# A change to a kernel

A Trainium2 kernel in raw Bass. Each change is traced through the code before it is run; then its result is given, and at the end why.

## The inputs

From the reference program:

~~~python
D_MODEL = 1024
BATCH = 1
SEQ = 2048
DEPTH = 1
CHUNK = 64
PLE_DIM = 256
CONV_DIM = 512
CONV_WIDTH = 31
N_HEADS = 8
N_KV_HEADS = 2
HEAD_DIM = 64
ATTN_DIM = N_HEADS * HEAD_DIM
KV_DIM = N_KV_HEADS * HEAD_DIM
GROUP = N_HEADS // N_KV_HEADS
WINDOW = 128
WINDOW_CHUNKS = WINDOW // CHUNK
ROPE_THETA = 10000.0
D_FF = 2816
FFN_CONV_WIDTH = 3
N_BRANCHES = 2
EPS = 1e-6
IN_DIM = 2 * CONV_DIM + ATTN_DIM + 2 * KV_DIM + N_BRANCHES * D_MODEL
kernel_name = "hybrid_conformer_swa_sink_gated_block"
_drawn_inputs = setup_inputs
def setup_inputs(seed: int = 0) -> dict:
    key = jax.random.key(seed)
    ks = jax.random.split(key, 24)
    L, D = DEPTH, D_MODEL
    gain = lambda k, n: 1.0 + _normal(k, (L, n), 0.05)
    return {
        "x": _normal(ks[0], (BATCH, SEQ, D), 1.0),
        "p": _normal(ks[1], (DEPTH, BATCH, SEQ, PLE_DIM), 1.0),
        "positions": (jnp.arange(SEQ, dtype=jnp.int32)[None, :]
                      + jax.random.randint(ks[2], (BATCH, 1), 0, 1024, dtype=jnp.int32)),
        "g_pre_mix": gain(ks[3], D),
        "w_in": _normal(ks[4], (L, D, IN_DIM), D ** -0.5),
        "conv_dw_w": _normal(ks[5], (L, CONV_WIDTH, CONV_DIM), CONV_WIDTH ** -0.5),
        "conv_dw_b": _normal(ks[6], (L, CONV_DIM), 0.02),
        "conv_ln_g": gain(ks[7], CONV_DIM),
        "conv_ln_b": _normal(ks[8], (L, CONV_DIM), 0.02),
        "w_conv_out": _normal(ks[9], (L, CONV_DIM, D), CONV_DIM ** -0.5),
        "attn_sinks": _normal(ks[10], (L, N_HEADS), 1.0),
        "w_attn_out": _normal(ks[11], (L, ATTN_DIM, D), ATTN_DIM ** -0.5),
        "w_out": _normal(ks[12], (L, D, D), D ** -0.5),
        "g_post_mix": gain(ks[13], D),
        "g_pre_ffn": gain(ks[14], D),
        "w_up": _normal(ks[15], (L, D, 2 * D_FF), D ** -0.5),
        "ffn_dw_w": _normal(ks[16], (L, FFN_CONV_WIDTH, D_FF), FFN_CONV_WIDTH ** -0.5),
        "ffn_dw_b": _normal(ks[17], (L, D_FF), 0.02),
        "w_down": _normal(ks[18], (L, D_FF, D), D_FF ** -0.5),
        "g_post_ffn": gain(ks[19], D),
        "w_ple": _normal(ks[20], (L, PLE_DIM, D), PLE_DIM ** -0.5),
        "w_ple_gate": _normal(ks[21], (L, D, D), D ** -0.5),
    }
def setup_inputs(seed=0):
    import zlib
    import numpy as np
    out = dict(_drawn_inputs(seed))
    spreads = {}
    factors = {'conv_ln_b': 3.695, 'attn_sinks': 8.0, 'ffn_dw_b': 5.066}
    for name, (base, spread) in spreads.items():
        noise = np.random.default_rng([zlib.crc32(name.encode()), seed]).standard_normal(out[name].shape)
        drawn = base * np.exp(spread * noise) if base else spread * noise
        out[name] = __import__('jax').numpy.asarray(drawn.astype(out[name].dtype))
    for name, factor in factors.items():
        out[name] = (out[name] * factor).astype(out[name].dtype)
    return out
~~~

## The kernel

This version passes the check below. Parts that the changes do not touch are left out, as marked.

~~~python
from contextlib import ExitStack
import numpy as np
import concourse.bass as bass
from concourse import mybir
F32 = mybir.dt.float32
F32R = mybir.dt.float32r
I32 = mybir.dt.int32
ALU = mybir.AluOpType
ACT = mybir.ActivationFunctionType
AX = mybir.AxisListType
ds = bass.ds
P = 128
D = 1024
SEQ = 2048
T = 512
CHUNKS = SEQ // T
TT = T // P
KD_ = D // P
CONV = 512
NC = CONV // P
TAPS = 31
HALO = TAPS - 1
EARLY = 15
LATE = TAPS - EARLY
HEADS = 8
HD = 64
PAIRS = HEADS // 2
# ... lines 28 to 30 left out
NF = FF // P
FB = (0, 8, 16, NF)
# ... lines 33 to 36 left out
SCALE = HD ** -0.5
SLOTS = 3
B_GLU = 0
B_QKV = B_GLU + 2 * NC
B_GA = B_QKV + PAIRS + 2
B_MRG = B_GA + KD_
B_WO = B_MRG + 2 * KD_
B_UP = [0, 0, 0]
# ... lines 45 to 48 left out
    B_UP[_q], B_DN[_q] = _at, _at + 2 * _n
# ... lines 50 to 53 left out
assert NB == 122
# ... lines 55 to 64 stand in the diff
        if c + 1 < CHUNKS:
            order += [(c + 1, b) for b in range(B_QKV, B_GA)]
# ... lines 67 to 93 left out
LN, POST, PRE, PF = range(4)
def norm_order():
    order = [("x", 0), (LN, 0)]
# ... lines 97 to 105 left out
SUM_AT = {key: n for n, key in enumerate(key for key in norm_order() if key[0] != "x")}
# ... lines 107 to 117 left out
def build_kernel(nc, x, p, positions, weights, columns, identity, split_weights, out):
    with ExitStack() as ctx:
        top = [(nc.sbuf_base + 63) // 64 * 64]
        def region(nbytes):
            at = top[0]
            top[0] += (nbytes + 63) // 64 * 64
            assert top[0] <= nc.sbuf_usable_end, top[0]
            return at
        def sb(name, shape, dt, at=None):
            n = 4 * int(np.prod(shape[1:]))
            return nc.alloc_sbuf_tensor_at(name, shape, dt, offset=region(n) if at is None else at)
        K = 1024
        w_hi = sb("w_hi", [P, SLOTS, 8, P], F32R)
        at = region(SLOTS * 4 * K)
        w_lo = sb("w_lo", [P, SLOTS, 8, P], F32R, at)
        w_stage = sb("w_stage", [P, SLOTS, 8, P], F32, at)
        u_hi = sb("u_hi", [P, KD_, T], F32R)
        u_lo = sb("u_lo", [P, KD_, T], F32R)
        at = region(32 * K)
        ca_hi = sb("ca_hi", [P, KD_, T], F32R, at)
        ca_lo = sb("ca_lo", [P, KD_, T], F32R, at + 16 * K)
# ... lines 139 to 141 left out
        at = region(32 * K)
        y_hi = sb("y_hi", [P, KD_, T], F32R, at)
        y_lo = sb("y_lo", [P, KD_, T], F32R, at + 16 * K)
        o_rows = sb("o_rows", [P, KD_, T], F32, at + 16 * K)
        h = sb("h", [P, KD_, T], F32)
        at = region(16 * K)
        gate_a = sb("gate_a", [P, KD_, T], F32, at)
        acc = sb("acc", [P, KD_, T], F32, at)
        o_last = sb("o_last", [P, KD_, T], F32, at)
        at = region(4 * (NC * (HALO + T) + NC * T))
        conv_in = sb("conv_in", [P, NC, HALO + T], F32, at)
        conv_acc = sb("conv_acc", [P, NC, T], F32, at + 4 * NC * (HALO + T))
        rows_u = sb("rows_u", [P, TT, D], F32, at)
# ... lines 155 to 158 left out
        ffn_et = sb("ffn_et", [P, NF], F32)
# ... lines 160 to 166 stand in the diff
        g_act = sb("g_act", [P, 2, T], F32, at + 4 * K)
        gate_b = sb("gate_b", [P, 2, T], F32, at)
        part_a = sb("part_a", [P, 2, T], F32, at + 4 * K)
        at = region(4 * K)
# ... lines 171 to 173 left out
        at = region(4 * K)
# ... lines 175 to 180 left out
        at = region(4 * K)
        rope_b = sb("rope_b", [P, 2, T], F32, at)
        probT = sb("probT", [P, 2, PAIRS, P], F32, at)
        y_tmp = sb("y_tmp", [P, 2, T], F32, at)
        ple_t = sb("ple_t", [P, 2, T], F32, at)
        at = region(6 * K)
# ... lines 187 to 192 left out
        at = region(4 * K)
# ... lines 194 to 207 left out
        n_r = sb("n_r", [P, TT], F32)
# ... lines 209 to 215 left out
        s_rec = sb("s_rec", [P, 2, PAIRS], F32)
# ... lines 217 to 223 stand in the diff
        SC = 0
        PV = 6
        OT = 4
        GB_BANK, CV_BANK, AT_BANK = (0, 2), (1, 3), (4, 5)
        WO_BANK = 0, 2, 6, 7, 1, 3, 4, 5
        UP_BANK = (0, 2), (1, 3), (4, 5)
        DN_BANK = 4, 5
        PT_BANK = 4
        PG_BANK = 2, 1, 3, 0, 4, 5, 6, 7
        def column(name, i=0):
            first, n = COLS[name]
            return col[:, first + i:first + i + 1]
# ... lines 236 to 242 left out
        def sem(name):
            return ctx.enter_context(nc.semaphore(name))
        def up_block(t):
            q = t // 8
            return B_UP[q] + 2 * (t - FB[q])
        def up_bank(t):
# ... lines 249 to 254 stand in the diff
            return acc[:, j] if c + 1 < CHUNKS else ple_last[:, j]
        def dn_done(q, j):
            return B_DN[q] + ((FB[q + 1] - FB[q]) * (j + 1) - 1) // 8
        def up_done(t, half):
            return up_block(1) + 1 if t < 2 else up_block(t) + half
# ... lines 260 to 268 left out
        x_squared, x_scaled, xu_done, xh_done, xh_out, u_hi_ready, u_lo_ready = map(
            sem, ("x_squared", "x_scaled", "xu_done", "xh_done", "xh_out", "u_hi_ready", "u_lo_ready"))
        root_ready, norm_step, diag_ready, bc_ready = map(sem, ("root_ready", "norm_step", "diag_ready", "bc_ready"))
        sq_ready, ss_added, ss_zeroed, ssum_done = map(sem, ("sq_ready", "ss_added", "ss_zeroed", "ssum_done"))
        trig_step, trig_ready, trig_done = map(sem, ("trig_step", "trig_ready", "trig_done"))
        glu_sig, glu_done, halo_in, halo_out, conv_tap = map(sem, ("glu_sig", "glu_done", "halo_in", "halo_out", "conv_tap"))
        rope_swapped, rope_step, rope_done, k_halo, v_out, vt_done, v_step, v_ready = map(
            sem, ("rope_swapped", "rope_step", "rope_done", "k_halo", "v_out", "vt_done", "v_step", "v_ready"))
        q_diag_ready, q_zeroed, v_cur_ready, qk_done, sm_step, sm_ready, exp_done, pn_step, pn_ready, t_done, pt_ready, \
            pv_done, ao_hi, ao_lo, gate_a_ready = map(sem, (
                "q_diag_ready", "q_zeroed", "v_cur_ready", "qk_done", "sm_step", "sm_ready", "exp_done", "pn_step", "pn_ready",
                "t_done", "pt_ready", "pv_done", "ao_hi", "ao_lo", "gate_a_ready"))
        ln_summed, mean_ready, ln_centred, ln_scaled, silu_ready, c_hi, c_lo = map(
            sem, ("ln_summed", "mean_ready", "ln_centred", "ln_scaled", "silu_ready", "c_hi", "c_lo"))
# ... lines 283 to 288 stand in the diff
        dn_first, dn_acc, p_turned, p_hi, p_lo = map(sem, ("dn_first", "dn_acc", "p_turned", "p_hi", "p_lo"))
        h3_step, h3_mid, h3_hi, h3_lo, ple_done, ple_out, ple_sig, ple_mul, out_ready, ot_done, os_out = map(
# ... lines 291 to 294 left out
        def _(sp):
            sp.dma_start(col[:, :], columns).then_inc(const_loaded, 16)
            sp.dma_start(ident[:, :], identity).then_inc(const_loaded, 16)
            def load_rows_u(c, t):
                sp.dma_start(rows_u[:, t], x[ds(c * T + t * P, P), :]).then_inc(x_loaded[t], 16)
# ... lines 300 to 328 left out
            for n in range(len(ORDER)):
# ... lines 330 to 338 stand in the diff
                if b == B_UP[0] + SLOTS + 3:
                    sp.wait_ge(u2_lo, c * KD_ + KD_)
# ... lines 341 to 357 left out
        def _(act):
# ... lines 359 to 361 left out
            def done(c, b):
                act.wait_ge(block_done, PLACE[c, b] + 1)
# ... lines 364 to 369 left out
            def sum_root(kind, c, count):
                act.wait_ge(ssum_done, SUM_AT[kind, c] + 1)
                root(ps[:, SMALL, 0:TT], count)
            def x_norm(c):
                for t in range(TT):
                    act.wait_ge(x_loaded[t], (c + 1) * 16)
                    copy(junk[:, :], rows_u[:, t], ACT.Square, accum_out=x_ss[:, t:t + 1]).then_inc(x_squared, 1)
                    act.wait_ge(x_squared, c * TT + t + 1)
# ... lines 378 to 384 stand in the diff
                if j >= 2:
                    act.wait_ge(glu_done, c * NC + j - 1)
# ... lines 387 to 400 left out
            def value_out(c):
                done(c, B_QKV + PAIRS + 1)
                copy(v_feat[:, :], ps[:, V_BANK], ACT.Copy).then_inc(v_out, 1)
# ... lines 404 to 426 left out
            def store_rows(c, f, staged):
                act.wait_ge(os_out, c * KD_ + f + 1)
                act.dma_start(out[ds(c * T, T), P * f:P * f + P].rearrange("(t p) d -> p t d", p=P),
                              four(staged[:, f])).then_inc(out_stored, 16)
# ... lines 431 to 460 left out
            def gate_b_tile(c, j):
                done(c, GB_BLOCK[j])
                if j >= 2:
                    act.wait_ge(merged, c * KD_ + j - 1)
                copy(gate_b[:, j % 2], ps[:, GB_BANK[j % 2]], ACT.Sigmoid).then_inc(gate_b_ready, 1)
# ... lines 466 to 488 left out
            def mid_square(c, j):
                act.wait_ge(h_mid, c * KD_ + j + 1)
                square(PRE, c, j, h[:, j], j % 2)
# ... lines 492 to 500 stand in the diff
                copy(g_act[:, t % 2], g_conv[:, t % 2], ACT.Gelu_apprx_tanh).then_inc(gelu_ready, 1)
                act.wait_ge(ft_ready, item)
                copy(f_hi[:, t % 8], f_tmp[:, t % 2], ACT.Copy).then_inc(f_hi_ready, 1)
# ... lines 504 to 518 left out
            def ple_gate(c, j):
                done(c, B_PG + max(j, 3))
                if j >= 2:
# ... lines 522 to 527 stand in the diff
                glu_gate(0, j)
                if j == 0:
# ... lines 530 to 552 stand in the diff
# ... lines 553 to 562 left out
# ... lines 563 to 581 stand in the diff
                if more:
                    sines(c + 1)
                for t in range(FB[1], FB[2]):
# ... lines 585 to 596 stand in the diff
# ... lines 597 to 623 left out
                if more:
# ... lines 625 to 632 stand in the diff
# ... lines 633 to 640 left out
            def product(bank, c, b, kk, hi, lo, start, stop):
                slot = PLACE[c, b] % SLOTS
                nc.tensor.matmul(bank, w_hi[:, slot, kk], hi, start=start, stop=False)
                nc.tensor.matmul(bank, w_hi[:, slot, kk], lo, start=False, stop=False)
                return nc.tensor.matmul(bank, w_lo[:, slot, kk], hi, start=False, stop=stop)
# ... lines 646 to 670 left out
            def token_sums(kind, c):
                pe.wait_ge(ss_added, SQ_AT[kind, c] + (NC if kind == LN else KD_) + 2)
                for t in range(TT):
                    last = nc.tensor.matmul(ps[:, SMALL, t:t + 1], ssum[:, P * t:P * t + P], ones[:, 0:1],
                                            start=True, stop=True)
                last.then_inc(ssum_done, 1)
            def spread(kind, c):
                pe.wait_ge(diag_ready, SUM_AT[kind, c] + 1)
                nc.tensor.matmul(ps[:, BC], ones[:, :], diag[:, :, :].rearrange("p t n -> p (t n)"),
                                 start=True, stop=True).then_inc(bc_ready, 1)
            def turn(bank, rows, f):
                for t in range(TT):
                    last = nc.tensor.transpose(ps[:, bank, P * t:P * t + P], rows[:, t, P * f:P * f + P], ident[:, :])
# ... lines 684 to 692 stand in the diff
                    pe.wait_ge(xh_out, c * KD_ + f)
                turn(XH_BANK, rows_h, f).then_inc(xh_done, 1)
# ... lines 695 to 726 left out
            def out_tile(c, f, bank):
                pe.wait_ge(out_ready, c * KD_ + f + 1)
                if f >= 2:
                    pe.wait_ge(os_out, c * KD_ + f - 1)
# ... lines 731 to 737 stand in the diff
# ... lines 738 to 766 left out
            def gate_b_block(c, j, between=None):
                if j >= 2:
                    pe.wait_ge(gate_b_ready, c * KD_ + j - 1)
                elif j == 1:
                    pe.wait_ge(gate_a_ready, c * KD_ + KD_ - 1)
                full_block(c, GB_BLOCK[j], GB_BANK[j % 2], u_hi, u_lo, between=between)
            def attention_outs(c, i):
                b = AT_BLOCK[i]
                ready(c, b)
                pe.wait_ge(ao_lo, c * SUB + SUB)
                if i == 0 and c > 0:
                    pe.wait_ge(os_out, c * KD_)
                for n in range(2):
                    if i:
                        pe.wait_ge(merged, c * KD_ + 2 * i + n - 1)
                    for k in range(NC):
                        last = product(ps[:, AT_BANK[n]], c, b, NC * n + k, ca_hi[:, NC + k], ca_lo[:, NC + k],
                                       k == 0, k == NC - 1)
                last.then_inc(block_done, 1)
# ... lines 786 to 806 stand in the diff
                else:
# ... lines 808 to 813 stand in the diff
# ... lines 814 to 876 left out
            for c in range(CHUNKS):
                more = c + 1 < CHUNKS
# ... lines 879 to 905 stand in the diff
                    ready(c, B_WO + j)
# ... lines 907 to 912 left out
                if more:
# ... lines 914 to 920 left out
                    pe.wait_ge(y2_out, c * KD_ + KD_)
                    glu_pair(c + 1, 3, between=lambda: spread(PRE, c))
# ... lines 923 to 947 stand in the diff
                if more:
                    full_block(c + 1, B_QKV, QK_BANK[0], u_hi, u_lo)
# ... lines 950 to 968 left out
                by_tile(c, B_PG, PG_BANK[0:4], y_hi, y_lo, h3_hi, h3_lo, c * KD_,
                        between=(lambda: value_rows(c + 1)) if more else None)
# ... lines 971 to 974 left out
# ... lines 975 to 987 stand in the diff
# ... lines 988 to 997 left out
            def done(c, b):
                dve.wait_ge(block_done, PLACE[c, b] + 1)
# ... lines 1000 to 1017 left out
            def token_norm(kind, c, count):
                norm(kind, c, ps[:, SMALL, 0:TT], count)
            def zero_sum():
                V.memset(ssum[:, :], 0.0).then_inc(ss_zeroed, 1)
            def add_square(kind, c, j):
# ... lines 1023 to 1025 left out
                dve.wait_ge(ss_added, q + 2)
# ... lines 1027 to 1037 stand in the diff
                trig_steps[0] += 1
                ins.then_inc(trig_step, 1)
                dve.wait_ge(trig_step, trig_steps[0])
            def angles(c):
# ... lines 1042 to 1044 left out
                for s in range(2):
# ... lines 1046 to 1051 left out
                    trig_link(V.tensor_scalar(r, r, s * np.pi / 2, PI_IN, ALU.add, ALU.min))
                    V.tensor_scalar(r, r, -PI_IN, None, ALU.max).then_inc(trig_ready, 1)
# ... lines 1054 to 1076 stand in the diff
                if c:
                    dve.wait_ge(halo_out, c)
# ... lines 1079 to 1084 stand in the diff
            def glu_keep(c):
                dve.wait_ge(glu_done, c * NC + NC)
# ... lines 1087 to 1130 left out
            def out_rows(c, f, bank, staged):
                dve.wait_ge(ot_done, c * KD_ + f + 1)
                V.tensor_scalar(staged[:, f], ps[:, bank], 1.0, None, ALU.mult).then_inc(os_out, 1)
            def attend(c, i):
                more = i + 1 < SUB // 2
                for s in range(2):
                    dve.wait_ge(exp_done, c * SUB + 2 * i + s + 1)
                    pn_link(V.tensor_tensor(s_den[:, s], s_den[:, s], s_sinke[:, s], ALU.add))
                    pn_link(V.reciprocal(s_rec[:, s], s_den[:, s]))
# ... lines 1140 to 1153 stand in the diff
                    ao = four(ps[:, PV + s])
# ... lines 1155 to 1162 stand in the diff
                    V.tensor_tensor(ssum[:, :], conv_acc[:, 0] if j == 1 else ssum[:, :], conv_acc[:, j],
                                    ALU.add).then_inc(ln_summed, 1)
# ... lines 1165 to 1185 left out
            def merge(c, i):
# ... lines 1187 to 1190 left out
                for n in range(2):
# ... lines 1192 to 1197 left out
                    if i:
                        dve.wait_ge(y_lo_ready, item - 2)
                    V.tensor_tensor(y_tmp[:, n], part_a[:, n], part_b[:, n], ALU.add).then_inc(yt_ready, 1)
# ... lines 1201 to 1206 stand in the diff
            def residual(c, j, step, there):
                dve.wait_ge(step, c * KD_ + j + 1)
                V.tensor_tensor(h[:, j], h[:, j], h_tmp[:, j % 2], ALU.add).then_inc(there, 1)
            def u2_tile(c, j):
                if j >= 2:
                    dve.wait_ge(u2_lo, c * KD_ + j - 1)
                V.scalar_tensor_tensor(u2_tmp[:, j % 2], h[:, j], column("g_pre_ffn", j), ps[:, BC],
                                       ALU.mult, ALU.mult).then_inc(u2_ready, 1)
            def u2_rest(c, j):
                dve.wait_ge(u2_hi, c * KD_ + j + 1)
                V.tensor_tensor(y_lo[:, j], u2_tmp[:, j % 2], y_hi[:, j].bitcast(F32), ALU.subtract).then_inc(u2_lo, 1)
            def edges(c):
# ... lines 1219 to 1221 left out
                V.tensor_tensor(ffn_edge[:, :, :], ffn_halo[:, :, :],
                                ffn_weight(0).unsqueeze(2).broadcast_to([P, NF, 2]), ALU.mult).then_inc(edge_step, 1)
                V.tensor_tensor(ffn_et[:, :], ffn_halo[:, :, 1], ffn_weight(1), ALU.mult).then_inc(edge_step, 1)
# ... lines 1225 to 1234 stand in the diff
                V.tensor_copy(ffn_halo[:, t], gate[:, T - 2:T]).then_inc(halo_kept, 1)
                dve.wait_ge(tap1_done, item)
                V.tensor_tensor(g_conv[:, n, 0:2], g_conv[:, n, 0:2], ffn_edge[:, t], ALU.add).then_inc(conv3_done, 1)
                V.scalar_tensor_tensor(g_conv[:, n, 2:T], gate[:, 0:T - 2], column("ffn_w", 3 * t), g_conv[:, n, 2:T],
# ... lines 1239 to 1244 stand in the diff
                dve.wait_ge(f_hi_ready, item)
# ... lines 1246 to 1278 left out
            angles(0)
# ... lines 1280 to 1286 stand in the diff
            glu(0, 3)
# ... lines 1288 to 1313 stand in the diff
                for j in range(4):
# ... lines 1315 to 1327 left out
                for j in range(KD_ + 1):
                    if j < KD_:
                        if j >= 2:
                            dve.wait_ge(h_mid, c * KD_ + j - 1)
# ... lines 1332 to 1337 stand in the diff
                        glu(c + 1, 0)
                    if more and j == 6:
                        glu(c + 1, 1)
                add_square(PRE, c, KD_ - 1)
# ... lines 1342 to 1359 stand in the diff
                    angles(c + 1)
# ... lines 1361 to 1365 left out
                for j in range(KD_):
                    add_down(c, 1, j)
                    if more and j == 4:
# ... lines 1369 to 1377 stand in the diff
                                    ALU.subtract).then_inc(p_lo, 1)
# ... lines 1379 to 1384 stand in the diff
                    if j:
# ... lines 1386 to 1410 left out
                if more:
# ... lines 1412 to 1419 stand in the diff
def weight_stream(w_in, w_conv_out, w_attn_out, w_out, w_up, w_down, w_ple, w_ple_gate):
# ... lines 1421 to 1423 left out
    def by_tile(w, columns):
        for k in range(8):
            for n in columns:
                tiles.extend(_tiles(w, [k], [n]))
# ... lines 1428 to 1439 left out
    merged = [None] * (2 * KD_)
# ... lines 1441 to 1469 left out
    def taps(w):
        return w.T.reshape(-1, P, w.shape[0]).transpose(1, 0, 2).reshape(P, -1)
    half = HD // 2
# ... lines 1473 to 1475 left out
        "g_pre_mix": cols(g_pre_mix), "conv_w": taps(conv_dw_w), "conv_b": cols(conv_dw_b), "ln_g": cols(conv_ln_g),
# ... lines 1477 to 1507 left out
~~~

## The check

Each version is built for the chip and then run in the instruction-level simulator with its race detector on. The run must end, and the outputs must be finite and agree with the reference within bounds. A version can fail by a data race, a semaphore race, a deadlock, NaN or inf, wrong values, a read of memory that it has not written, or a refusal by the build. The simulator fills memory that was never written with NaN and refuses most reads of bytes that still belong to an earlier tile.

## Change 1, to the kernel above

~~~diff
--- before.py
+++ after.py
@@ -55,10 +55,13 @@
 GB_BLOCK = [B_MRG + i for i in (0, 1, 3, 5, 8, 9, 12, 13)]
 AT_BLOCK = [B_MRG + i for i in (2, 6, 10, 14)]
 CV_BLOCK = [B_MRG + i for i in (4, 7, 11, 15)]
+FIRST_MERGE = [b for i in range(4) for b in (GB_BLOCK[2 * i], GB_BLOCK[2 * i + 1], AT_BLOCK[i])] + CV_BLOCK
 def block_order():
     order = [(0, b) for b in range(B_GLU, B_GA)]
     for c in range(CHUNKS):
-        order += [(c, b) for b in range(B_GA, B_UP[0])]
+        order += [(c, b) for b in range(B_GA, B_MRG)]
+        order += [(c, b) for b in (FIRST_MERGE if c == 0 else range(B_MRG, B_WO))]
+        order += [(c, b) for b in range(B_WO, B_UP[0])]
         if c + 1 < CHUNKS:
             order += [(c + 1, b) for b in range(B_GLU, B_QKV)]
         order += [(c, b) for b in range(B_UP[0], B_WP)]
@@ -160,7 +163,9 @@
         k_dup = sb("k_dup", [P, 2, CH + T], F32)
         v_odd = sb("v_odd", [P, TT, P], F32)
         v_even = sb("v_even", [P, TT + 1, P], F32)
-        v_feat = sb("v_feat", [P, T], F32)
+        at = region(2 * K)
+        v_feat = sb("v_feat", [P, T], F32, at)
+        r_last = sb("r_last", [P, T], F32, at)
         at = region(8 * K)
         qT = sb("qT", [P, PAIRS, T], F32, at)
         g_conv = sb("g_conv", [P, 2, T], F32, at)
@@ -217,7 +222,8 @@
         ps = ctx.enter_context(nc.psum_tensor("ps", [P, 8, T], F32))
         SMALL, BC = 6, 7
         GLU_BANK = (1, 3), (0, 2), (1, 3), (4, 5)
-        XU_BANK, XH_BANK = 0, 2
+        XH_BANK = 2
+        CONV_BANK = 6, 7
         QK_BANK = 0, 2, 1, 3, 4
         V_BANK = 5
         GA_BANK = 2
@@ -249,6 +255,10 @@
             return UP_BANK[t if t < 3 else (t + 1) % 2]
         def dn_bank(q, j):
             return DN_BANK[j % 2]
+        def xu_bank(c, f):
+            return 0 if c else f % 4
+        def cv_bank(c, i):
+            return AT_BANK if c == 0 and i % 2 else CV_BANK
         def ple_bank(c, j):
             return (0, 6 if c + 1 < CHUNKS else 2)[j % 2]
         def ple_tile(c, j):
@@ -283,6 +293,7 @@
         gate_b_ready, part_a_ready, merged, yt_ready, y_hi_ready, y_lo_ready, y2_out = map(
             sem, ("gate_b_ready", "part_a_ready", "merged", "yt_ready", "y_hi_ready", "y_lo_ready", "y2_out"))
         mid_step, h_mid, u2_ready, u2_hi, u2_lo = map(sem, ("mid_step", "h_mid", "u2_ready", "u2_hi", "u2_lo"))
+        r_ready, gate_scaled, val_scaled = map(sem, ("r_ready", "gate_scaled", "val_scaled"))
         halo_kept, edge_step, edge_ready, tap0_ready, tap1_done, conv3_done, gelu_ready, ft_ready, f_hi_ready, f_lo_ready = map(
             sem, ("halo_kept", "edge_step", "edge_ready", "tap0_ready", "tap1_done", "conv3_done", "gelu_ready", "ft_ready",
                   "f_hi_ready", "f_lo_ready"))
@@ -330,9 +341,10 @@
                 c, b = ORDER[n]
                 if n >= SLOTS - 1 and FRESH[n - (SLOTS - 1)]:
                     store_block(n - (SLOTS - 1))
-                if c + 1 < CHUNKS and 0 <= b - (B_MRG + 9) < TT:
+                rows_with = (CV_BLOCK[2], CV_BLOCK[3], B_WO, B_WO + 1) if c == 0 else range(B_MRG + 9, B_MRG + 9 + TT)
+                if c + 1 < CHUNKS and b in rows_with:
                     sp.wait_ge(silu_ready, (c + 1) * NC)
-                    load_rows_u(c + 1, b - (B_MRG + 9))
+                    load_rows_u(c + 1, rows_with.index(b))
                 if 0 <= b - (B_WO + SLOTS - 1) < TT:
                     sp.wait_ge(block_done, PLACE[c, B_WO - 1] + 1)
                     load_rows_h(c, b - (B_WO + SLOTS - 1))
@@ -378,7 +390,7 @@
                 root(x_ss[:, :], D)
             def u_tile(c, f):
                 act.wait_ge(xu_done, c * KD_ + f + 1)
-                copy(u_hi[:, f], ps[:, XU_BANK + 2 * (f % 2) * (c == 0)], ACT.Identity, bias=0.0,
+                copy(u_hi[:, f], ps[:, xu_bank(c, f)], ACT.Identity, bias=0.0,
                      scale=column("g_pre_mix", f)).then_inc(u_hi_ready, 1)
             def glu_gate(c, j):
                 done(c, B_GLU + 2 * j + 1)
@@ -492,9 +504,15 @@
             def u2_tile(c, j):
                 act.wait_ge(u2_ready, c * KD_ + j + 1)
                 copy(y_hi[:, j], u2_tmp[:, j % 2], ACT.Copy).then_inc(u2_hi, 1)
+            def h_split(c, j):
+                act.wait_ge(h_mid, c * KD_ + j + 1)
+                copy(y_hi[:, j], h[:, j], ACT.Identity, bias=0.0, scale=column("g_pre_ffn", j)).then_inc(u2_hi, 1)
             def up(c, t):
                 item = c * NF + t + 1
-                done(c, up_done(t, 0))
+                if c + 1 < CHUNKS:
+                    done(c, up_done(t, 0))
+                else:
+                    act.wait_ge(gate_scaled, t + 1)
                 copy(g_conv[:, t % 2], ps[:, up_bank(t)[0]], ACT.Identity, bias=column("ffn_b", t),
                      scale=column("ffn_w", 3 * t + 2)).then_inc(tap0_ready, 1)
                 act.wait_ge(conv3_done, 2 * item)
@@ -522,6 +540,9 @@
                     act.wait_ge(ple_mul, c * KD_ + j - 1)
                 copy(ple_sg[:, j % 2], ps[:, PG_BANK[j]], ACT.Sigmoid).then_inc(ple_sig, 1)
             x_norm(0)
+            act.wait_ge(norm_step, 6)
+            for t in range(TT // 2, TT):
+                copy(rows_u[:, t], rows_u[:, t], ACT.Identity, bias=0.0, scale=n_r[:, t:t + 1]).then_inc(x_scaled, 1)
             for f in range(KD_):
                 u_tile(0, f)
             for j in range(NC):
@@ -530,23 +551,24 @@
                     sines(0)
             for j in range(PAIRS + 1):
                 rope_swap(0, j)
+            value_out(0)
             attend_q(0, 0)
-            value_out(0)
             value_rows(0)
             for c in range(CHUNKS):
                 more = c + 1 < CHUNKS
                 attend_exp(c, 0)
                 for i in range(SUB // 2):
                     attend(c, i)
-                gate_b_tile(c, 0)
                 if c == 0:
+                    for j in range(6):
+                        gate_b_tile(c, j)
                     centred_squares(c, 0, NC)
-                gate_b_tile(c, 1)
-                if c == 0:
                     sum_root(LN, c, CONV)
+                    gate_b_tile(c, 6)
+                    gate_b_tile(c, 7)
                     silu(c, 0, NC)
                 for i in range(KD_ // 2):
-                    if i:
+                    if c:
                         gate_b_tile(c, 2 * i)
                         gate_b_tile(c, 2 * i + 1)
                     merge_y(c, i)
@@ -563,19 +585,21 @@
                 sum_root(POST, c, D)
                 if more:
                     glu_gate(c + 1, 0)
-                for j in range(5):
-                    mid_square(c, j)
-                if more:
+                    for j in range(5):
+                        mid_square(c, j)
                     glu_gate(c + 1, 1)
-                for j in range(5, KD_):
-                    mid_square(c, j)
-                sum_root(PRE, c, D)
-                if more:
+                    for j in range(5, KD_):
+                        mid_square(c, j)
+                    sum_root(PRE, c, D)
                     glu_gate(c + 1, 2)
-                for j in range(KD_):
-                    u2_tile(c, j)
-                if more:
+                    for j in range(KD_):
+                        u2_tile(c, j)
                     glu_gate(c + 1, 3)
+                else:
+                    for j in range(KD_):
+                        h_split(c, j)
+                        mid_square(c, j)
+                    sum_root(PRE, c, D)
                 for t in range(FB[0], FB[1]):
                     up(c, t)
                 first_down(c)
@@ -585,12 +609,13 @@
                     up(c, t)
                 if more:
                     centred_squares(c + 1, 0, NC)
-                    sum_root(LN, c + 1, CONV)
                 for k in range(NP):
                     act.wait_ge(p_turned, c * NP + k + 1)
                     copy(f_hi[:, FN - NP + k], ps[:, PT_BANK + k], ACT.Copy).then_inc(p_hi, 1)
                 for t in range(FB[2], FB[3]):
                     up(c, t)
+                    if more and t == FB[2] + 1:
+                        sum_root(LN, c + 1, CONV)
                 for j in range(KD_):
                     act.wait_ge(dn_acc, c * 2 * KD_ + KD_ + j + 1)
                     square(PF, c, j, acc[:, j], j % 2)
@@ -625,8 +650,11 @@
                     silu(c + 1, 0, NC)
                 for j in range(4, KD_):
                     ple_gate(c, j)
-            for f in range(KD_):
-                store_rows(CHUNKS - 1, f, o_last)
+                    if not more and j >= 5:
+                        store_rows(c, 2 * j - 10, o_last)
+                        store_rows(c, 2 * j - 9, o_last)
+            store_rows(CHUNKS - 1, 6, o_last)
+            store_rows(CHUNKS - 1, 7, o_last)
             act.wait_ge(out_stored, CHUNKS * 16 * KD_)
         @block.tensor
         def _(pe):
@@ -684,9 +712,10 @@
                 return last
             def u_rows(c, f):
                 pe.wait_ge(x_scaled, c * TT + TT)
-                if f >= 1 + (c == 0):
-                    pe.wait_ge(u_lo_ready, c * KD_ + f - (c == 0))
-                turn(XU_BANK + 2 * (f % 2) * (c == 0), rows_u, f).then_inc(xu_done, 1)
+                held = 1 if c else 4
+                if f >= held:
+                    pe.wait_ge(u_lo_ready, c * KD_ + f - held + 1)
+                turn(xu_bank(c, f), rows_u, f).then_inc(xu_done, 1)
             def h_rows(c, f):
                 pe.wait_ge(xh_loaded, (c + 1) * TT * 16)
                 if f:
@@ -731,7 +760,7 @@
                 elif c + 1 < CHUNKS:
                     pe.wait_ge(ple_sig, c * KD_ + 5 + f)
                 else:
-                    pe.wait_ge(ple_sig, c * KD_ + 7 + f)
+                    pe.wait_ge(ple_sig, c * KD_ + 1 + f)
                 for t in range(TT):
                     last = nc.tensor.transpose(ps[:, bank, P * t:P * t + P], h[:, f, P * t:P * t + P], ident[:, :])
                 last.then_inc(ot_done, 1)
@@ -786,21 +815,25 @@
             def conv_outs(c, i):
                 b = CV_BLOCK[i]
                 ready(c, b)
-                if i:
+                if i == 0:
+                    pe.wait_ge(gate_a_ready, c * KD_ + KD_)
+                elif c:
                     pe.wait_ge(merged, c * KD_ + 2 * i)
-                else:
-                    pe.wait_ge(gate_a_ready, c * KD_ + KD_)
+                elif i == 1:
+                    pe.wait_ge(merged, KD_)
+                else:
+                    pe.wait_ge(part_a_ready, 2 * i - 2)
                 for k in range(NC):
                     pe.wait_ge(c_lo, c * NC + k + 1)
                     for n in range(2):
-                        last = product(ps[:, CV_BANK[n]], c, b, 2 * k + n, ca_hi[:, k], ca_lo[:, k], k == 0, k == NC - 1)
+                        last = product(ps[:, cv_bank(c, i)[n]], c, b, 2 * k + n, ca_hi[:, k], ca_lo[:, k], k == 0, k == NC - 1)
                 last.then_inc(block_done, 1)
             def conv_mean(c):
                 pe.wait_ge(ln_summed, (c + 1) * (NC - 1))
                 if c == 0:
                     pe.wait_ge(ao_lo, SUB)
                 nc.tensor.matmul(ps[:, BC], ones[:, :], ssum[:, :], start=True, stop=True).then_inc(mean_ready, 1)
-            def up(c, t):
+            def up(c, t, between=None):
                 if t == 2:
                     if c + 1 < CHUNKS:
                         pe.wait_ge(glu_done, (c + 1) * NC + NC)
@@ -808,6 +841,8 @@
                     pe.wait_ge(ft_ready, c * NF + (t - 2 if t < 5 else t - 1))
                 for half in range(2):
                     full_block(c, up_block(t) + half, up_bank(t)[half], y_hi, y_lo)
+                    if half == 0 and between is not None:
+                        between()
             def down(c, q, between=None):
                 count = FB[q + 1] - FB[q]
                 def free(j):
@@ -879,27 +914,35 @@
                 scores(c, 0)
                 for i in range(SUB // 2):
                     attend(c, i)
-                gate_b_block(c, 0)
-                gate_b_block(c, 1, between=(lambda: conv_mean(0)) if c == 0 else None)
-                attention_outs(c, 0)
                 if c == 0:
-                    token_sums(LN, 0)
-                gate_b_block(c, 2, between=(lambda: spread(LN, 0)) if c == 0 else None)
-                conv_outs(c, 0)
-                gate_b_block(c, 3)
-                attention_outs(c, 1)
-                conv_outs(c, 1)
-                for i in range(2, KD_ // 2):
-                    gate_b_block(c, 2 * i)
-                    gate_b_block(c, 2 * i + 1)
-                    attention_outs(c, i)
-                    conv_outs(c, i)
+                    for i in range(KD_ // 2):
+                        gate_b_block(c, 2 * i)
+                        gate_b_block(c, 2 * i + 1, between=(None, None, lambda: conv_mean(0), lambda: spread(LN, 0))[i])
+                        attention_outs(c, i)
+                        if i == 2:
+                            token_sums(LN, 0)
+                    for i in range(KD_ // 2):
+                        conv_outs(c, i)
+                else:
+                    gate_b_block(c, 0)
+                    gate_b_block(c, 1)
+                    attention_outs(c, 0)
+                    gate_b_block(c, 2)
+                    conv_outs(c, 0)
+                    gate_b_block(c, 3)
+                    attention_outs(c, 1)
+                    conv_outs(c, 1)
+                    for i in range(2, KD_ // 2):
+                        gate_b_block(c, 2 * i)
+                        gate_b_block(c, 2 * i + 1)
+                        attention_outs(c, i)
+                        conv_outs(c, i)
                 pe.wait_ge(gate_b_ready, c * KD_ + KD_)
                 by_tile(c, B_WO, WO_BANK[0:4], y_hi, y_lo, y_hi_ready, y_lo_ready, c * KD_)
                 pe.wait_ge(merged, c * KD_ + KD_)
                 for j in range(4, KD_):
-                    pe.wait_ge(y2_out, c * KD_ + 2)
                     def turns(f):
+                        pe.wait_ge(y2_out, c * KD_ + 2)
                         if more:
                             u_rows(c + 1, f)
                         h_rows(c, f)
@@ -923,25 +966,28 @@
                 else:
                     token_sums(POST, c)
                     spread(POST, c)
+                pe.wait_ge(y2_out, c * KD_ + KD_)
+                if more:
+                    pe.wait_ge(glu_done, (c + 1) * NC + 3)
+                else:
+                    pe.wait_ge(xh_out, c * KD_ + KD_)
+                by_tile(c, B_UP[0], UP_BANK[0] + UP_BANK[1], y_hi, y_lo, u2_hi, u2_lo, c * KD_)
+                if not more:
                     token_sums(PRE, c)
-                    spread(PRE, c)
-                pe.wait_ge(y2_out, c * KD_ + KD_)
-                if more:
-                    pe.wait_ge(glu_done, (c + 1) * NC + 3)
-                by_tile(c, B_UP[0], UP_BANK[0] + UP_BANK[1], y_hi, y_lo, u2_hi, u2_lo, c * KD_)
                 for t in range(2, FB[1]):
-                    up(c, t)
+                    up(c, t, between=(lambda: spread(PRE, c)) if not more and t == 2 else None)
                 down(c, 0)
                 for t in range(FB[1], FB[2]):
                     up(c, t)
                 down(c, 1, between=(lambda: conv_mean(c + 1)) if more else None)
-                if more:
-                    token_sums(LN, c + 1)
                 turn_p(c)
                 for t in range(FB[2], FB[3]):
-                    up(c, t)
-                    if more and t == FB[2]:
-                        spread(LN, c + 1)
+                    if more and t == FB[2] + 1:
+                        up(c, t, between=lambda: token_sums(LN, c + 1))
+                    elif more and t == FB[2] + 3:
+                        up(c, t, between=lambda: spread(LN, c + 1))
+                    else:
+                        up(c, t)
                 down(c, 2)
                 pe.wait_ge(ft_ready, (c + 1) * NF)
                 pe.wait_ge(p_lo, c * NP + NP)
@@ -975,13 +1021,19 @@
                 if more:
                     pe.wait_ge(v_ready, c + 2)
                 ple_gate(c, 5)
+                if not more:
+                    out_tile(c, 0, PG_BANK[0])
+                    out_tile(c, 1, PG_BANK[1])
                 pe.wait_ge(ple_out, c * KD_ + KD_)
                 ple_gate(c, 6)
+                if not more:
+                    out_tile(c, 2, PG_BANK[0])
+                    out_tile(c, 3, PG_BANK[1])
                 pe.wait_ge(h3_step, (c + 1) * KD_)
                 ple_gate(c, 7)
                 if not more:
-                    for f in range(KD_):
-                        out_tile(c, f, 6 + f % 2)
+                    for f in range(4, KD_):
+                        out_tile(c, f, PG_BANK[f % 2])
         @block.vector
         def _(dve):
             V = nc.vector
@@ -1027,11 +1079,11 @@
                 V.tensor_tensor(ssum[:, :], ssum[:, :], sq[:, j % 2], ALU.add).then_inc(ss_added, 1)
             def x_norm(c):
                 norm("x", c, x_ss[:, :], D)
-                for t in range(TT):
+                for t in range(TT if c else TT // 2):
                     V.tensor_scalar(rows_u[:, t], rows_u[:, t], n_r[:, t:t + 1], None, ALU.mult).then_inc(x_scaled, 1)
             def u_tile(c, f):
                 dve.wait_ge(u_hi_ready, c * KD_ + f + 1)
-                V.scalar_tensor_tensor(u_lo[:, f], ps[:, XU_BANK + 2 * (f % 2) * (c == 0)], column("g_pre_mix", f),
+                V.scalar_tensor_tensor(u_lo[:, f], ps[:, xu_bank(c, f)], column("g_pre_mix", f),
                                        u_hi[:, f].bitcast(F32), ALU.mult, ALU.subtract).then_inc(u_lo_ready, 1)
             trig_steps = [0]
             def trig_link(ins):
@@ -1054,23 +1106,29 @@
             tapped = [0]
             last_tap = [0] * NC
             next_tap = [0] * NC
+            conv_chunk = [0]
             def tap(j):
                 t = next_tap[j]
                 next_tap[j] += 1
                 src = conv_in[:, j, ds(t, T)]
-                dst = conv_acc[:, j]
+                last = TAPS - 1 if conv_chunk[0] else (EARLY, EARLY, EARLY // 2, EARLY // 2)[j]
+                dst = ps[:, CONV_BANK[j % 2]] if t < last else conv_acc[:, j]
+                old = ps[:, CONV_BANK[j % 2]] if t <= last else conv_acc[:, j]
                 if t == 0:
+                    if j >= 2:
+                        dve.wait_ge(conv_tap, last_tap[j - 2])
                     V.tensor_scalar(dst, src, column("conv_w", j * TAPS), column("conv_b", j),
                                     ALU.mult, ALU.add).then_inc(conv_tap, 1)
                 else:
                     dve.wait_ge(conv_tap, last_tap[j])
-                    V.scalar_tensor_tensor(dst, src, column("conv_w", t + j * TAPS), dst, ALU.mult,
+                    V.scalar_tensor_tensor(dst, src, column("conv_w", t + j * TAPS), old, ALU.mult,
                                            ALU.add).then_inc(conv_tap, 1)
                 tapped[0] += 1
                 last_tap[j] = tapped[0]
             def taps(n):
                 for _ in range(n):
-                    j = min(range(NC), key=lambda j: next_tap[j])
+                    pair = (0, 1) if conv_chunk[0] and next_tap[1] < TAPS else (2, 3) if conv_chunk[0] else range(NC)
+                    j = min(pair, key=lambda j: next_tap[j])
                     if next_tap[j] < TAPS:
                         tap(j)
             def glu_halo(c):
@@ -1079,6 +1137,7 @@
                 V.tensor_copy(conv_in[:, :, 0:HALO], conv_halo[:, :, :]).then_inc(halo_in, 1)
                 dve.wait_ge(halo_in, c + 1)
                 next_tap[:] = [0] * NC
+                conv_chunk[0] = c
             def glu(c, j):
                 dve.wait_ge(glu_sig, c * NC + j + 1)
                 V.tensor_tensor(conv_in[:, j, HALO:], ps[:, GLU_BANK[j][0]], glu_sg[:, j % 2], ALU.mult).then_inc(glu_done, 1)
@@ -1140,14 +1199,14 @@
                     V.tensor_tensor(prob[:, s], prob[:, s], s_rec[:, s].unsqueeze(2).broadcast_to([P, PAIRS, P]),
                                     ALU.mult).then_inc(pn_ready, 1)
                 if c == 0:
-                    taps(6 if more else LATE)
+                    taps(4)
                 if more:
                     score_maxima(c, i + 1)
                 if c > 0:
                     for f in (2 * i, 2 * i + 1):
                         out_rows(c - 1, f, OT + f % 2, o_rows)
-                if c == 0 and more:
-                    taps(4)
+                if c == 0:
+                    taps(3)
                 for s in range(2):
                     dve.wait_ge(ao_hi, c * SUB + 2 * i + s + 1)
                     now = ds(2 * CH * i + CH * s, CH)
@@ -1155,8 +1214,8 @@
                     V.tensor_tensor(ca_lo[0:CH, NC:, now], ao[0:CH, :, 0:CH], ca_hi[0:CH, NC:, now].bitcast(F32), ALU.subtract)
                     V.tensor_tensor(ca_lo[CH:P, NC:, now], ao[CH:P, :, CH:P], ca_hi[CH:P, NC:, now].bitcast(F32),
                                     ALU.subtract).then_inc(ao_lo, 1)
-                if c == 0 and more:
-                    taps(LATE - 10)
+                if c == 0:
+                    taps(2)
             def ln_sum(c):
                 dve.wait_ge(conv_tap, (c + 1) * NC * TAPS)
                 for j in range(1, NC):
@@ -1201,6 +1260,25 @@
                     dve.wait_ge(y_hi_ready, item)
                     V.tensor_tensor(y_lo[:, 2 * i + n], y_tmp[:, n], y_hi[:, 2 * i + n].bitcast(F32),
                                     ALU.subtract).then_inc(y_lo_ready, 1)
+            def merge_attention(i):
+                done(0, AT_BLOCK[i])
+                for n in range(2):
+                    dve.wait_ge(gate_b_ready, 2 * i + n + 1)
+                    V.tensor_tensor(h[:, 2 * i + n], ps[:, AT_BANK[n]], gate_b[:, n], ALU.mult).then_inc(merged, 1)
+            def merge_conv(i):
+                done(0, CV_BLOCK[i])
+                for n in range(2):
+                    item = 2 * i + n + 1
+                    V.tensor_tensor(part_a[:, n], ps[:, cv_bank(0, i)[n]], gate_a[:, 2 * i + n],
+                                    ALU.mult).then_inc(part_a_ready, 1)
+                    dve.wait_ge(part_a_ready, item)
+                    dve.wait_ge(merged, item)
+                    if i:
+                        dve.wait_ge(y_lo_ready, item - 2)
+                    V.tensor_tensor(y_tmp[:, n], part_a[:, n], h[:, 2 * i + n], ALU.add).then_inc(yt_ready, 1)
+                    dve.wait_ge(y_hi_ready, item)
+                    V.tensor_tensor(y_lo[:, 2 * i + n], y_tmp[:, n], y_hi[:, 2 * i + n].bitcast(F32),
+                                    ALU.subtract).then_inc(y_lo_ready, 1)
             def normed(c, j, gain, step):
                 V.scalar_tensor_tensor(h_tmp[:, j % 2], acc[:, j], column(gain, j), ps[:, BC],
                                        ALU.mult, ALU.mult).then_inc(step, 1)
@@ -1225,10 +1303,21 @@
                 dve.wait_ge(edge_step, at + 2)
                 V.tensor_tensor(ffn_edge[:, :, 0], ffn_edge[:, :, 0], ffn_et[:, :], ALU.add).then_inc(edge_ready, 1)
                 dve.wait_ge(edge_ready, c + 1)
+            def keep_root():
+                dve.wait_ge(bc_ready, SUM_AT[PRE, CHUNKS - 1] + 1)
+                V.tensor_copy(r_last[:, :], ps[:, BC]).then_inc(r_ready, 1)
+                dve.wait_ge(r_ready, 1)
+            def h_rest(c, j):
+                dve.wait_ge(u2_hi, c * KD_ + j + 1)
+                V.scalar_tensor_tensor(y_lo[:, j], h[:, j], column("g_pre_ffn", j), y_hi[:, j].bitcast(F32),
+                                       ALU.mult, ALU.subtract).then_inc(u2_lo, 1)
             def up(c, t, among=(0, 0, 0)):
                 item = c * NF + t + 1
                 n = t % 2
                 gate = ps[:, up_bank(t)[0]]
+                if c + 1 == CHUNKS:
+                    done(c, up_done(t, 0))
+                    V.tensor_tensor(gate, gate, r_last[:, :], ALU.mult).then_inc(gate_scaled, 1)
                 dve.wait_ge(tap0_ready, item)
                 V.scalar_tensor_tensor(g_conv[:, n, 1:T], gate[:, 0:T - 1], column("ffn_w", 3 * t + 1), g_conv[:, n, 1:T],
                                        ALU.mult, ALU.add).then_inc(tap1_done, 1)
@@ -1239,6 +1328,10 @@
                                        ALU.mult, ALU.add).then_inc(conv3_done, 1)
                 taps(among[0])
                 done(c, up_done(t, 1))
+                if c + 1 == CHUNKS:
+                    val = ps[:, up_bank(t)[1]]
+                    V.tensor_tensor(val, val, r_last[:, :], ALU.mult).then_inc(val_scaled, 1)
+                    dve.wait_ge(val_scaled, t + 1)
                 dve.wait_ge(gelu_ready, item)
                 V.tensor_tensor(f_tmp[:, n], g_act[:, n], ps[:, up_bank(t)[1]], ALU.mult).then_inc(ft_ready, 1)
                 taps(among[1])
@@ -1280,7 +1373,7 @@
             glu(0, 0)
             glu(0, 1)
             dve.wait_ge(glu_done, 2)
-            for t in range(EARLY):
+            for t in range(EARLY + 1):
                 tap(0)
                 tap(1)
             glu(0, 2)
@@ -1288,26 +1381,36 @@
             glu_keep(0)
             key_halo(0)
             for j in range(PAIRS + 1):
-                for t in range(min(EARLY, 4 * j), min(EARLY, 4 * j + 4)):
-                    tap(2)
-                    tap(3)
                 if j == PAIRS:
                     zero_queries(0)
                 rope(0, j)
+                if j < PAIRS:
+                    for n in range(4):
+                        tap(2 + n % 2)
             for c in range(CHUNKS):
                 more = c + 1 < CHUNKS
                 score_maxima(c, 0)
                 for i in range(SUB // 2):
                     attend(c, i)
                 if c == 0:
+                    taps(12)
+                    merge_attention(0)
+                    taps(14)
+                    merge_attention(1)
+                    taps(14)
                     ln_sum(0)
                     ln_centre(0)
                     ln_squares(0)
+                    merge_attention(2)
                     token_norm(LN, 0, CONV)
                     ln_scale(0)
                     ln_rest(0, 0, NC)
-                for i in range(KD_ // 2):
-                    merge(c, i)
+                    merge_attention(3)
+                    for i in range(KD_ // 2):
+                        merge_conv(i)
+                else:
+                    for i in range(KD_ // 2):
+                        merge(c, i)
                 zero_sum()
                 if more:
                     x_norm(c + 1)
@@ -1332,6 +1435,8 @@
                         normed(c, j, "g_post_mix", mid_step)
                     if j >= 1:
                         residual(c, j - 1, mid_step, h_mid)
+                    if not more and j >= 1:
+                        h_rest(c, j - 1)
                     if j >= 2:
                         add_square(PRE, c, j - 2)
                     if more and j == 1:
@@ -1342,18 +1447,18 @@
                 token_norm(PRE, c, D)
                 if more:
                     glu(c + 1, 2)
-                else:
-                    zero_sum()
-                dve.wait_ge(bc_ready, SUM_AT[PRE, c] + 1)
-                dve.wait_ge(h_mid, (c + 1) * KD_)
-                for j in range(KD_ + 1):
-                    if j < KD_:
-                        u2_tile(c, j)
-                    if j >= 1:
-                        u2_rest(c, j - 1)
-                if more:
+                    dve.wait_ge(bc_ready, SUM_AT[PRE, c] + 1)
+                    dve.wait_ge(h_mid, (c + 1) * KD_)
+                    for j in range(KD_ + 1):
+                        if j < KD_:
+                            u2_tile(c, j)
+                        if j >= 1:
+                            u2_rest(c, j - 1)
                     glu(c + 1, 3)
                     glu_keep(c + 1)
+                else:
+                    zero_sum()
+                    keep_root()
                 for t in range(FB[0], FB[1]):
                     up(c, t, (2, 2, 2) if more and t + 1 < FB[1] else (0, 0, 0))
                 if more:
@@ -1369,9 +1474,6 @@
                         ln_centre(c + 1)
                     if more and j >= 4:
                         add_square(LN, c + 1, j - 4)
-                if more:
-                    token_norm(LN, c + 1, CONV)
-                    zero_sum()
                 for k in range(NP):
                     dve.wait_ge(p_hi, c * NP + k + 1)
                     V.tensor_tensor(f_lo[:, FN - NP + k], ps[:, PT_BANK + k], f_hi[:, FN - NP + k].bitcast(F32),
@@ -1379,6 +1481,9 @@
                 for t in range(FB[2], FB[3]):
                     up(c, t)
                     if more and t == FB[2] + 1:
+                        token_norm(LN, c + 1, CONV)
+                        zero_sum()
+                    if more and t == FB[2] + 3:
                         ln_scale(c + 1)
                 for j in range(KD_):
                     add_down(c, 2, j)
@@ -1412,8 +1517,9 @@
                     ln_rest(c + 1, 0, NC)
                 for j in range(4, KD_):
                     ple_add(c, j)
-            for f in range(KD_):
-                out_rows(CHUNKS - 1, f, 6 + f % 2, o_last)
+                    if not more:
+                        for f in (2 * j - 8, 2 * j - 7):
+                            out_rows(c, f, PG_BANK[f % 2], o_last)
             dve.wait_ge(root_ready, len(NORM_AT))
 def _tiles(w, rows, cols):
     return [w[r * P:(r + 1) * P, n * P:(n + 1) * P] for r, n in zip(rows, cols)]
~~~

### Trace

1. Hunks in order.
- `FIRST_MERGE`, `block_order`: chunk 0 merge blocks run as four (GB, GB, AT) triples, then four CV.
- `r_last` is laid over `v_feat`.
- `CONV_BANK = 6, 7`; `xu_bank` is 0..3 in chunk 0; `cv_bank` alternates (1,3) and (4,5) in chunk 0.
- New semaphores `r_ready`, `gate_scaled`, `val_scaled`.
- SP `rows_with`; ACT `u_tile`, `h_split`, `up`, x scaling of rows 2 and 3, `value_out` order, gate tiles, last-chunk stores.
- PE `u_rows`, `out_tile`, `conv_outs`, merge order, PRE and LN sums moved, last outputs interleaved.
- DVE `x_norm`, `tap`, `taps`, `attend` counts, `merge_attention`, `merge_conv`, `keep_root`, `h_rest`, `up`, the main loop and output rows.

2. Tap totals in chunk 0. `range(EARLY + 1)` gives j=0,1 sixteen taps each. The rope loop gives j=2,3 two each for four trips, eight each. Sum 48. `attend` gives (4+3+2)*4 = 36, then 12+14+14 = 40. 48+36+40 = 124 = 4*31, matching `ln_sum`'s wait for `NC * TAPS`.

3. Does any partial sum remain in banks 6, 7 when attention uses PV = 6, 7? For j=0,1 `last` is 15, and t=15 reads PSUM and writes `conv_acc`. For j=2,3 `last` is 7, and t=7 moves out. Both happen before `score_maxima`. j=2 at t=0 waits `last_tap[0]`, so bank 6 was drained. Closed for PV. The bank of the value transposes is in left-out lines.

4. Later chunks: `last` = 30, pair (0,1) runs to 31 each, then (2,3). With next_tap (31,30) the pair is still (0,1) and picks j=1. The first tap of j=2 waits j=0's t=30. These taps start in `up(c, 0)`, after DVE's last `u2_tile` read of BC. `conv_mean(c+1)` writes bank 7 only after `ln_summed`, which follows all taps. UP uses 0-5, DN 4, 5. Each tap has at most one PSUM input, any other from SBUF, and an fp32 output: legal for VectorE by the Trainium skill's PSUM page. Each dependent tap waits `conv_tap`.

5. x path. ACT scales rows 2, 3 after `norm_step` 6; DVE rows 0, 1. `x_scaled` reaches 4 and PE waits 4, so the mixture of engines cannot meet the wait early. Whether step 6 is the one that finishes `n_r` is in the left-out `norm`.

6. `u_rows` chunk 0: f=4 waits `u_lo_ready` 1, f=7 waits 4; tile f-4 was read by ACT before DVE's subtraction. Bank reuse among u tiles closes. After f=7, GLU pair 0 writes banks 1, 3, which now held tiles 5 and 7. If that pair waited only tile by tile, PE would overwrite bank 1 early. The chunk-0 PE preamble is left out, so this stays open; a full wait on u would close it.

7. Chunk 0 merge, walked as a schedule. PE: GB0, GB1, AT0, GB2, GB3, AT1, GB4, GB5 with `conv_mean`. ACT gate tile 5 needs `merged` 4, given by `merge_attention(1)`, before DVE's `ln_sum`. `conv_mean` needs three `ln_summed`, issued with no need of GB5. ACT then squares; DVE adds them; PE does AT2 (merged 3, 4) and `token_sums`. DVE does `merge_attention(2)` (merged 6), then `token_norm`. PE `spread` inside GB7 waits `diag_ready`, which needs only ACT's root, placed before gate tile 6. ACT tile 7 needs merged 6: present. `silu` follows, `ln_rest` follows, then `merge_attention(3)`. AT3 waits merged 5 and 6. No cycle.

8. CV banks: i=0 uses 1, 3; i=1 uses 4, 5 after merged 8; i=2 uses 1, 3 after `part_a_ready` 2; i=3 uses 4, 5 after 4. Every earlier reader is covered. In chunk 0 `merged` no longer means that CV was read, so is WO j=4 into bank 1 safe? `by_tile` over WO takes the y semaphores to `y_lo_ready` 8, and each follows its `part_a` read. Closed, as far as `by_tile` waits per k as its arguments say.

9. `h` as scratch: `merge_conv` waits `merged, item` before reading. ACT rewrites `h` from `h_rows`, which waits `y2_out` 2, after WO matmuls that needed all y. `part_a[n]` is rewritten after `y_hi_ready` of the previous item, past the reading add. Closed.

10. SP at CV2 waits `silu_ready` 4 before row loads. That needs blocks only to GB7 (position 10), loaded earlier than CV2 (position 14). No deadlock. Rows land at CV2, CV3, WO, WO+1, before `u_rows(1, f)` at WO+4. `split_weights` addressing is left out.

11. Moving `y2_out` 2 into `turns`: blocks j=4.. write 1, 3, 4, 5, already free; the turns write 0 and 2 behind the wait.

12. Last chunk. ACT: split j, square j. DVE trip j: residual j-1, `h_rest(j-1)`, add_square j-2. Square 2 needs sum 0, done on trip 2; `h_rest(2)` on trip 3 needs split 2, issued before square 2. Trip 8 handles j=7. `y_hi` is rewritten after root POST, thus after WO. UP's first four banks include XH bank 2; the new `xh_out` wait covers it.

13. Scale r is per token, so W(gh)·r equals W(ghr). `keep_root` waits `bc_ready`; PE issues `spread` between halves of up(2), needing DVE only up to `token_norm`. DVE scales gate after `done(c, up_done(t, 0))`; ACT waits `gate_scaled` t+1; DVE taps wait `tap0_ready`; the value product waits `val_scaled`. The halo stays scaled in both chunks. The `r_last` write follows the last reads of `v_feat` through `v_ready`, attention and the merge.

14. LN shift: token_sums inside up(17), root after ACT's up(17), `token_norm` after DVE's up(17), spread inside up(19), `ln_scale` after up(19). FB[3]=22 leaves room. `zero_sum` still precedes the PF squares.

15. Outputs: out_tile 0 writes bank 2 after `ple_sig` 1, tile 1 bank 1 after 2; from f=2 `os_out` f-1 guards the reuse. DVE j=4 drains 0,1, j=5 drains 2,3, j=6 drains 4,5 (out_ready 6 exists), j=7 drains 6,7. ACT j=5 stores 0,1 after os_out 2, needing no later ACT work; j=6 and j=7 are alike. Stores 6, 7 follow. `o_last` lies over `acc`, whose final reads feed `h3_step`, before the gates. Eight stores keep the total.

16. Weighing: no printed line yields a fault. The riskiest new access is the PSUM tap accumulation in banks 6, 7, closed by t = `last` moving to `conv_acc` before PV, and by `ln_summed` later. Open points are GLU pair 0 behind `xu_bank` 1, 3 (a race if waited by tile), the value-transpose bank and the step count 6. The forecast is a pass.

Verdict before the run: it passes the check (chance of passing: 72 in 100).

### Result

The version passed the check. It also gave the right result on a Trainium2 chip.

## Why change 1 passed

A near version failed with a data race:

~~~text
RaceCondition: Single-core race (core 0)
WRITE(ps) without proper synchronization with prior op READ(ps) which is DVE instruction #537, but this WRITE is only synchronized with DVE instructions through #536.
[cut]
~~~

From that version to this one:

~~~diff
--- before.py
+++ after.py
@@ -1116,4 +1116,6 @@
                 old = ps[:, CONV_BANK[j % 2]] if t <= last else conv_acc[:, j]
                 if t == 0:
+                    if j >= 2:
+                        dve.wait_ge(conv_tap, last_tap[j - 2])
                     V.tensor_scalar(dst, src, column("conv_w", j * TAPS), column("conv_b", j),
                                     ALU.mult, ALU.add).then_inc(conv_tap, 1)
~~~

The change moves the convolution's partial sums out of four separate `conv_acc[:, j]` tiles into two PSUM banks: `dst = ps[:, CONV_BANK[j % 2]] if t < last`. Tiles 0 and 2 now share bank 6, and tiles 1 and 3 share bank 7. For t > 0, `dve.wait_ge(conv_tap, last_tap[j])` waits only up to the count of the tile's own last tap, so it need not cover the latest tap of another tile. At t = 0 the first write of j = 2 or 3 overwrites a bank that tap t = `last` of j - 2, or an earlier one, has read as `old`.

The added `if j >= 2: dve.wait_ge(conv_tap, last_tap[j - 2])` orders that write. By then tile j - 2 has passed `last`: 16 taps in chunk 0 reach t = 15, and later chunks run the pair (0, 1) to 31 taps before (2, 3).

The near version lacks only that wait. The checker reported a WRITE(ps) unordered with READ(ps) of DVE instruction #537, synchronized only through #536. The pair is likely a first tap of tile 2 or 3 against the last PSUM-reading tap of tile 0 or 1; the message does not name the chunk or bank.

The rule comes from the message: program order on DVE does not order a write behind an earlier read of the same PSUM bytes. Before the change each j had its own `conv_acc` tile, so no such wait was needed. The near version on a chip: not run.

The trace in hindsight. The forecast was right. Steps 3 and 4 decided it: step 3 says "j=2 at t=0 waits `last_tap[0]`", and step 4 gives the same wait for later chunks. Step 16 credits the move to `conv_acc` at t = `last` and omits that wait, without which the near version raced. The tap total of 48 + 36 + 40 = 124 = 4*31 recounts correctly. The pass settles, for the simulator, step 6's doubt over GLU pair 0 on banks 1 and 3, step 3's over the value-transpose bank, and step 5's over `norm_step` 6. Those three rested on left-out lines, as did `by_tile`'s waits in step 8 and `split_weights` in step 10.

To carry over. When accumulators that each had their own buffer are folded into shared PSUM banks, check that the first write of each new tenant comes behind a wait that covers the previous tenant's last read, or behind an explicit drain, even when both run on the Vector engine.
